# A two-layer transformer block with mixed attention heads and feed-forward network

A Trainium2 kernel in Tile, and a series of changes to it. Each change is traced through the code, then its result is given.

The kernel streams [128, 8, 128] weight units from HBM through six `raw` slots, splits each into a float32r `hi` and its remainder `lo`, and adds three products per 128-row chunk into PSUM banks. `slot` runs one unit and calls `fire` at six phases. The functions registered there with `place` and `at` evacuate earlier banks and run the softmax, top-k, norm and transpose steps of the mixer between the matmuls. The activations stay transposed in `h`, with 16 meta tokens in front of 256 sequence tokens, and per-token norm factors are applied when banks are evacuated. The kernel enters `tc.manual_schedule()`, so each engine's stream follows the written order, while semaphores and slot releases are generated from the tile accesses.

## The inputs

The reference program's inputs, by name, type and shape:

~~~text
x: float32 [1, 256, 1024]
meta: float32 [16, 1024]
rel_bias: float32 [32, 12]
w_in: float32 [2, 1024, 3912]
norm_mix: float32 [2, 1024]
diff_lambda: float32 [2, 4, 32]
diff_norm: float32 [2, 64]
ret_norm: float32 [2, 256]
w_out: float32 [2, 1024, 1024]
norm_ff: float32 [2, 1024]
w_ff1: float32 [2, 1024, 4096]
w_ff2: float32 [2, 4096, 1024]
final_norm: float32 [1024]
~~~

## The kernel

This version passes the check below. Parts that the changes do not touch are left out, as marked.

~~~python
import math
from contextlib import ExitStack
import concourse.bass as bass
import concourse.tile as tile
from concourse import mybir
from concourse._compat import with_exitstack
F = mybir.dt.float32
R = mybir.dt.float32r
AF = mybir.ActivationFunctionType
OP = mybir.AluOpType
AX = mybir.AxisListType
D = 1024
SEQ = 256
NM = 16
T = SEQ + NM
DEPTH = 2
EPS = 1e-6
FILL = 2.0 ** 126
MARK = -3.0e38
TOPK = min(256, SEQ // 4)
NBUCKET = 32
N_IN, N_OUT, N_F1, N_F2 = 31, 8, 32, 32
N_UNITS = N_IN + N_OUT + N_F1 + N_F2
C_ID, C_ONES, C_COS, C_SIN, C_NEG, C_DEC, C_DECM, C_EXP = 0, 128, 256, 528, 800, 1072, 2608, 2880
C_M2, C_M4, C_ALL = 2896, 2928, 2992
P_MIX, P_FF, P_DN, P_RN = 0, 16, 32, 34
P_ALL = 38
PHASES = ("evac", "none", "quarter", "half", "most", "all")
PLACES = {
    "i_head": (33, 34, 36, 40, 46, 45, 52, 46),
    "i_round": (55, 57, 62, 64, 74, 77, 86, 91),
    "i_mask": (94,),
    "b_pair": (70, 87),
    "b_norm": (78, 79, 95, 98),
    "b_keys": (80, 83, 96, 101),
    "b_keys2": (92, 95, 104, 110),
    "a_bias": (96, 98, 107, 113, 131, 132, 140, 145),
    "a_pair": (105, 116, 134, 148),
    "a_norm": (109, 110, 119, 127, 137, 144, 155, 156),
    "a_keys": (117, 122, 127, 138, 145, 154, 163, 168),
    "b_values": (86,),
    "b_meta": (115,),
    "e_wi2": (28,),
    "r_pv": (124, 167),
    "r_norm": (125, 171),
    "r_scale": (129, 179),
# ... lines 47 to 49 left out
    "c_values": (139,),
    "c_meta": (162,),
    "a_meta": (169,),
    "b_first": (91,),
    "b_soft": (74, 84),
    "a_soft": (124, 136),
    "a_pv": (175, 181, 187, 195),
    "factor": (17, 18, 23),
    "block_factors": (27,),
}
AFTER = {
    "e_ki": 24,
    "e_wi": 14,
# ... lines 63 to 79 left out
LAST_FFN = [(1, j) for j in range(4)]
# ... lines 81 to 83 left out
NRAW = 6
POOL_LO = (5, 6, 7, 8, 10, 11, 12, 13, 14, 15, 16, 17, 20, 24, 28, 34, 36)
LATE_LO = (1, 13, 15, 18, 30, 35, 36, 37, 38)
@with_exitstack
def block_kernel(ctx: ExitStack, tc: tile.TileContext, W, hin, cst, onehot, rbe, par, fin, dlam, out):
    nc = tc.nc
    ctx.enter_context(tc.manual_schedule())
    V, S, G, PE = nc.vector, nc.scalar, nc.gpsimd, nc.tensor
    const = ctx.enter_context(tc.tile_pool(name="const", bufs=1))
    wpool = ctx.enter_context(tc.tile_pool(name="wpool", bufs=4))
    ckp = ctx.enter_context(tc.tile_pool(name="ckp", bufs=16))
    work = ctx.enter_context(tc.tile_pool(name="work", bufs=1))
    small = ctx.enter_context(tc.tile_pool(name="small", bufs=3))
    dram = ctx.enter_context(tc.tile_pool(name="dram", bufs=1, space=bass.MemoryType.DRAM))
    pmm = ctx.enter_context(tc.tile_pool(name="pmm", bufs=4, space=bass.MemoryType.PSUM))
    pat = ctx.enter_context(tc.tile_pool(name="pat", bufs=4, space=bass.MemoryType.PSUM))
    def ck(shape, dt, name):
        return ckp.tile(shape, dt, name=name, tag="ck")
    def att():
        return pat.tile([128, 512], F, name="att", tag="att")
    def acc_bank():
        return pmm.tile([128, 512], F, name="mm", tag="mm")
    def wk(shape, name, dt=F):
        return work.tile(shape, dt, name=name)
    def ta(name, shape=(128, T)):
        return work.tile(list(shape), F, name=name, tag="ta", bufs=9)
    def tb(name, shape=(128, 416)):
        return work.tile(list(shape), F, name=name, tag="tb", bufs=7)
    events = {}
    def at(slot, phase, f, *a):
        events.setdefault((slot, phase), []).append((f, a))
    def fire(slot, phase):
        for f, a in events.pop((slot, phase), []):
            f(*a)
    def place(slot, p, f, *a):
        at(slot + p // 6, PHASES[p % 6], f, *a)
    raws, split = {}, {}
    def load(i, parts=1):
        if i >= DEPTH * N_UNITS or i in raws:
            return
        raw = wpool.tile([128, 8, 128], F, name="raw", bufs=NRAW)
        n = 8 // parts
        for a in range(parts):
            nc.sync.dma_start(raw[:, a * n:a * n + n], W[i // N_UNITS, i % N_UNITS][:, a * n:a * n + n])
        raws[i] = raw
    def to_hi(i, parts=1, eng=None):
        if i >= DEPTH * N_UNITS or ("hi", i) in split:
            return
        raw = raws[i]
        hi = wpool.tile([128, 8, 128], R, name="hi")
        n = 8 // parts
        for a in range(parts):
            p = slice(a * n, a * n + n)
            if eng is G:
                G.tensor_scalar(hi[:, p], raw[:, p], 1.0, 0.0, OP.mult, OP.add)
            else:
                S.activation(hi[:, p], raw[:, p], AF.Copy)
        split["hi", i] = hi
    def to_lo(i, parts=1, which=None):
        if which is None and (i >= DEPTH * N_UNITS or ("lo", i) in split):
            return
        raw, hi = raws[i], split["hi", i]
        lo = split["lo", i] if which == 1 else wpool.tile([128, 8, 128], R, name="lo")
        n = 8 // parts
        eng = G if i % N_UNITS in POOL_LO else V
        for a in range(parts) if which is None else (which,):
            p = slice(a * n, a * n + n)
            eng.tensor_tensor(lo[:, p], raw[:, p], hi[:, p].bitcast(F), OP.subtract)
        split["lo", i] = lo
    def mm(ps, wt, xs, ks, first=True, last=True):
        hi, lo = wt
        for j, k in enumerate(ks):
            xh, xl = xs(k)
            PE.matmul(ps, hi[:, k, :], xh, start=first and j == 0, stop=False)
            PE.matmul(ps, hi[:, k, :], xl, start=False, stop=False)
            PE.matmul(ps, lo[:, k, :], xh, start=False, stop=last and j == len(ks) - 1)
    def first_pair(cols, xs):
        ps = acc_bank(), acc_bank()
        wt = [(split.pop(("hi", i)), split.pop(("lo", i))) for i in range(2)]
        for k in range(8):
            for i in range(2):
                mm(ps[i][:, cols[i]], wt[i], xs, (k,), k == 0, k == 7)
            if k == 3:
                to_hi(3)
        for i in range(2):
            for p in PHASES:
                fire(i, p)
            to_hi(i + 3)
            to_lo(i + 2)
            load(i + NRAW + 2)
        return ps
    def slot(i, ps, cols, xs, first=True, last=True, ks=tuple(range(8)), then=None):
        fire(i, "evac")
        fire(i, "none")
        if ps is None:
            ps = acc_bank()
        wt = split.pop(("hi", i)), split.pop(("lo", i))
        mm(ps[:, cols], wt, xs, ks[:2], first, False)
        fire(i, "quarter")
        mm(ps[:, cols], wt, xs, ks[2:4], False, False)
        if then is None:
            if i % N_UNITS != N_IN + 1:
                to_hi(i + 3)
            if i % N_UNITS not in LATE_LO:
                to_lo(i + 2)
            load(i + NRAW + 2)
        fire(i, "half")
        if then is None:
            to_lo(i + 2)
        else:
            then()
        mm(ps[:, cols], wt, xs, ks[4:6], False, False)
        fire(i, "most")
        mm(ps[:, cols], wt, xs, ks[6:], False, last)
        fire(i, "all")
        return ps, wt
    h = const.tile([128, 8, T], F, name="h")
    uh = const.tile([128, 8, T], R, name="uh")
    ul = const.tile([128, 8, T], R, name="ul")
    pr = const.tile([128, P_ALL], F, name="pr")
    cs = const.tile([128, C_ALL], F, name="cs")
    for i in range(2):
        raws[i] = wpool.tile([128, 8, 128], F, name="raw", bufs=NRAW)
    for a in (0, 4):
        for i in range(2):
            nc.scalar.dma_start(raws[i][:, a:a + 4], W[0, i][:, a:a + 4])
    warm = const.tile([128, 1], F, name="warm")
    V.memset(warm, 0.0)
    S.activation(warm, warm, AF.Exp)
    z = const.tile([128, 128], F, name="z")
    G.memset(z, 0.0)
    idle = att()
    for _ in range(12):
        PE.matmul(idle[:, :128], z, z, start=True, stop=True)
    for a in range(0, 8, 2):
        nc.sync.dma_start(h[:, a:a + 2, :], hin[:, a:a + 2, :])
        if a == 0:
            nc.sync.dma_start(pr, par)
    load(2, 2)
    nc.sync.dma_start(cs[:, :C_COS], cst[:, :C_COS])
    nc.sync.dma_start(cs[:, C_NEG:C_DEC], cst[:, C_NEG:C_DEC])
    nc.sync.dma_start(cs[:, C_EXP:], cst[:, C_EXP:])
    ident = cs[:, C_ID:C_ID + 128]
    ones = cs[:, C_ONES:C_ONES + 128]
    cos = cs[:, C_COS:C_COS + T]
    sin = cs[:, C_SIN:C_SIN + T]
    cneg = cs[:, C_NEG:C_NEG + T]
# ... lines 231 to 235 left out
    nb = const.tile([128, 12, T], F, name="nb")
    vbdT = const.tile([128, 8, 128], F, name="vbdT")
    kbdT = const.tile([128, 2, 32], F, name="kbdT")
    kmA = const.tile([128, 4, 32], F, name="kmA")
    kmB = const.tile([128, 2, 64], F, name="kmB")
    smT = const.tile([128, 2, T], F, name="smT")
    ss = const.tile([128, 12], F, name="ss")
    lam = const.tile([128, DEPTH], F, name="lam")
    dns = const.tile([128, DEPTH], F, name="dns")
    linit = [0.8 - 0.6 * math.exp(-0.3 * l) for l in range(DEPTH)]
    sacc = {}
    def norm_in(k, q0, gcol):
        g = pr[:, gcol + k:gcol + k + 1]
        S.activation(uh[:, k, q0:], h[:, k, q0:], AF.Copy, scale=g)
        V.scalar_tensor_tensor(ul[:, k, q0:], h[:, k, q0:], g, uh[:, k, q0:].bitcast(F), OP.mult, OP.subtract)
    def norm_sq(k, q0, eng, part=0):
        if k == 0:
            sacc.clear()
        sq = ta("sq") if part in sacc else tb("sacc", (128, T)) if part else wk([128, T], "sacc")
        S.activation(sq[:, q0:], h[:, k, q0:], AF.Square)
        if part in sacc:
            eng.tensor_tensor(sacc[part][:, q0:], sacc[part][:, q0:], sq[:, q0:], OP.add)
        else:
            sacc[part] = sq
    def token_factor(q0):
        starts = (16, 144, 0) if q0 == 0 else (16, 144)
        n = len(starts)
        ps = att()
        for b, t0 in enumerate(starts):
            for part in range(len(sacc)):
                PE.matmul(ps[:, b:b + 1], sacc[part][:, t0:t0 + 128], ones[:, 0:1],
                          start=part == 0, stop=part == len(sacc) - 1)
        v = small.tile([128, 3], F, name="nv")
        V.tensor_scalar(v[:, :n], ps[:, :n], 1.0 / D, EPS, OP.mult, OP.add)
        r = small.tile([128, 3], F, name="nr")
        G.tensor_tensor(r[:, :n], v[:, :n], nhalf[:, :n], OP.pow)
        return r
    bcast = {}
    def factor_to_rows(s, key, q0, squared):
        def one():
            bcast["r"] = token_factor(q0)
        def two():
            r, dg = bcast["r"], ta("dg")
            bcast["dg"] = dg
            for b in range(2):
                S.activation(dg[:, 16 + 128 * b:144 + 128 * b], ident, AF.Copy, scale=r[:, b:b + 1])
            if q0 == 0:
                S.activation(dg[:, 0:16], ident[:, 0:16], AF.Copy, scale=r[:, 2:3])
        def square():
            pb = att()
            PE.matmul(pb[:, q0:T], ones, sacc[0][:, q0:], start=True, stop=True)
            bc = work.tile([128, T], F, name="bc", bufs=2)
            V.tensor_scalar(bc[:, q0:], pb[:, q0:T], 1.0 / D, EPS, OP.mult, OP.add)
            V.reciprocal(bc[:, q0:], bc[:, q0:])
            bcast[key] = bc
        def three():
            pb = att()
            PE.matmul(pb[:, q0:T], ones, bcast["dg"][:, q0:T], start=True, stop=True)
            bc = work.tile([128, T], F, name="bc", bufs=2)
            S.activation(bc[:, q0:], pb[:, q0:T], AF.Copy)
            bcast[key] = bc
        if squared:
            place(s, AFTER["square"], square)
            return
        for p, f in zip(PLACES["factor"], (one, two, three)):
            place(s, p, f)
    to_hi(0, 2, G)
    split["hi", 1] = wpool.tile([128, 8, 128], R, name="hi")
    for k in range(8):
        norm_in(k, 0, P_MIX)
        if k in (1, 5):
            p = slice(k - 1, k + 3)
            S.activation(split["hi", 1][:, p], raws[1][:, p], AF.Copy)
            for i in range(2):
                to_lo(i, 2, k // 4)
    to_hi(2, 2)
    to_lo(2, 2)
    for k in range(8):
        norm_sq(k, 0, V if k % 2 else G, k % 2)
    for i in range(3, NRAW + 2):
        load(i)
    def late_constants(a, z):
        nc.scalar.dma_start(cs[:, a:z], cst[:, a:z])
    at(14, "half", late_constants, C_COS, C_NEG)
    at(20, "half", late_constants, C_DEC, C_EXP)
    def clear():
        for z in (vbdT, smT[64:128]):
            G.memset(z, 0.0)
        G.memset(ss, 1.0)
    at(4, "none", clear)
    def bias_rows():
        oh = tb("oh", (NBUCKET + 1, 400))
        nc.scalar.dma_start(oh, onehot)
        rb = wk([NBUCKET + 1, 12], "rb")
        nc.scalar.dma_start(rb, rbe)
        dl = tb("dl", (128, DEPTH, 2, 2, 32))
        nc.scalar.dma_start(dl.rearrange("p a b c d -> p (a b c d)"),
                          bass.AP(tensor=dlam.tensor, offset=dlam.offset, ap=[[0, 128], [1, DEPTH * 128]]))
        bcast["oh"], bcast["rb"], bcast["dl"] = oh, rb, dl
    def bias_table():
        ps = att()
        PE.matmul(ps[:12, :400], bcast["rb"], bcast["oh"], start=True, stop=True)
        row = tb("row", (12, 400))
        V.tensor_copy(row, ps[:12, :400])
        bcast["row"] = row
    def bias_write():
        row = bcast["row"]
        scr = dram.tile([32, 12, 400], F, name="scr")
        nc.scalar.dma_start(scr.rearrange("p h c -> h p c"), row[:, None, :].to_broadcast([12, 32, 400]))
        bcast["scr"] = scr[:]
    def bias_read(a, h0, n):
        s = bcast["scr"]
        nc.scalar.dma_start(nb[32 * a:32 * a + 32, h0:h0 + n],
                            bass.AP(tensor=s.tensor, offset=s.offset + 127 - 32 * a + 400 * h0,
                                    ap=[[4799, 32], [400, n], [1, T]]))
    def lambdas():
# ... lines 352 to 355 left out
        sd = small.tile([128, DEPTH, 2], F, name="sd", bufs=1)
# ... lines 357 to 371 left out
    def meta_cols(x):
        return x[:, 0:288].rearrange("p (t c) -> p t c", t=2)[:, :, 0:16]
    def mixer(l):
        b = l * N_UNITS
        q0 = 0 if l == 0 else NM
        first = l == 0
        st = {}
        key = ("bc", l)
        factor_to_rows(b, key, 0, False)
        def block_factors():
            for n, mask in ((2, mask2), (4, mask4)):
                f = small.tile([128, n, 16], F, name="bf%d" % n, bufs=1)
                V.tensor_tensor(f, mask, bcast[key][:, None, 0:16].to_broadcast([128, n, 16]), OP.mult)
                st["bf", n] = f
        def blocks_of(dst, ps, n):
            V.tensor_tensor(dst.rearrange("p (a c) -> p a c", a=n), ps[:, None, 0:16].to_broadcast([128, n, 16]),
                            st["bf", n], OP.mult)
        def e_ki(ps):
            bc = bcast[key]
            f = att()[:, :T]
            k2 = ck([128, 2, T], R, "ki")
            kh, kl = k2[:, 0], k2[:, 1]
            V.tensor_tensor(f[64:128], ps[64:128, :T], bc[64:128], OP.mult)
            V.tensor_tensor(kh[64:128], ps[64:128, :T], bc[64:128], OP.mult)
            S.activation(kh[0:64], f[64:128], AF.Copy)
            for r in (slice(64, 128), slice(0, 64)):
                V.tensor_tensor(kl[r], f[64:128], kh[64:128].bitcast(F), OP.subtract)
            st["ki"] = kh, kl
        def e_wi(ps):
            wiT = wk([8, T], "wiT")
            S.activation(wiT, ps[0:8, :T], AF.Copy, scale=8.0 ** -0.5 * 64.0 ** -0.5)
            st["wiT"] = wiT
        def e_wi2():
            pw = att()
            for t in range(2):
                PE.transpose(pw[:, t * 8:t * 8 + 8], st["wiT"][:, 16 + 128 * t:144 + 128 * t], ident[:8, :8])
            wi = small.tile([128, 2, 8], F, name="wi", bufs=1)
            V.tensor_copy(wi, pw[:, :16].rearrange("p (t h) -> p t h", t=2))
            st["wi"] = wi
        def e_qi(ps, m):
            if m % 2 == 0:
                st["qi", m // 2] = ck([128, 4, T], R, "qi")
            for a in range(2):
                x = st["qi", m // 2][:, 2 * (m % 2) + a]
                r, o = slice(64 * a, 64 * a + 64), slice(64 - 64 * a, 128 - 64 * a)
                S.activation(x[r, NM:], ps[r, NM:T], AF.Copy)
                V.tensor_tensor(x[o, NM:], ps[r, NM:T], x[r, NM:].bitcast(F), OP.subtract)
        def e_mul(ps, name, m, n, n0, scale=None):
            bc = bcast[key]
            if name not in st:
                st[name] = ck([128, n, T], F, name)
            o = st[name][:, m, n0:]
            if scale is None:
                V.tensor_tensor(o, ps[:, n0:T], bc[:, n0:], OP.mult)
                if first:
                    blocks_of(kmA[:, m], ps, 2)
            else:
                V.scalar_tensor_tensor(o, ps[:, n0:T], scale, bc[:, n0:], OP.mult, OP.mult)
        def b_split(ps, name, m, n0, scale):
            if name not in st:
                st[name] = ck([128, 2, T], F, name)
            V.scalar_tensor_tensor(st[name][:, m, n0:], ps[:, n0:T], scale, bcast[key][:, n0:], OP.mult, OP.mult)
            if first and name == "kb":
                blocks_of(kmB[:, m], ps, 4)
        def e_v(ps, name, c0, vs):
            vt = ta("vt")
            S.activation(vt, ps[:, :T], AF.Copy)
            c = 32 * (vs if vs < 4 else vs % 2)
            blocks_of(vbdT[:, vs, c:c + 32], ps, 2)
            st["vt", vs] = vt
        def e_v2(name, c0, vs):
            vt = st.pop(("vt", vs))
            if name not in st:
                st[name] = ck([128, 2, 512], F, name)
            pt = att()
            for t in range(2):
                PE.transpose(pt[:, t * 128:t * 128 + 128], vt[:, 16 + 128 * t:144 + 128 * t], ident)
            for t in range(2):
                S.activation(st[name][:, t, c0:c0 + 128], pt[:, t * 128:t * 128 + 128], AF.Copy,
                             scale=bcast["r"][:, t:t + 1])
        def rot_tables():
            st["cosr"] = wk([128, T], "cosr")
            st["sinr"] = wk([128, T], "sinr")
            V.tensor_tensor(st["cosr"], cos, bcast[key], OP.mult)
            V.tensor_tensor(st["sinr"], sin, bcast[key], OP.mult)
# ... lines 457 to 468 left out
        def e_gate(ps, m):
            if m == 0:
                st["sil"] = ck([128, 2, T], F, "sil")
            x, e = ta("gx"), ta("ge")
            V.tensor_tensor(x[:, q0:], ps[:, q0:T], bcast[key][:, q0:], OP.mult)
            S.activation(e[:, q0:], x[:, q0:], AF.Exp, scale=-1.0)
            st["g", m] = (x, e)
        def e_gate2(m):
            x, e = st.pop(("g", m))
            V.tensor_scalar(e[:, q0:], e[:, q0:], 1.0, None, OP.add)
            V.reciprocal(e[:, q0:], e[:, q0:])
            V.tensor_tensor(st["sil"][:, m, q0:], x[:, q0:], e[:, q0:], OP.mult)
# ... lines 481 to 494 left out
        def i_round(_):
            acc = st["acc"]
            m8 = [small.tile([128, 8], F, name="m8") for _ in range(2)]
            for m, sl in zip(m8, (T0, T1)):
                V.max(m, acc[:, sl])
            for m, sl in zip(m8, (T0, T1)):
                V.match_replace(acc[:, sl], m, acc[:, sl], MARK)
        def i_mask():
            st["mask"] = wk([128, 416], "mask")
            V.tensor_scalar(st["mask"], st["acc"], -2.0e38, FILL, OP.is_ge, OP.mult)
        def softmax_parts(ps, t, bias0, bias1, mn, sm, e=None):
            V.tensor_tensor_reduce(t[:, T0], ps[:, T0], bias0, 1.0, 3.0e38, OP.add, OP.min, mn[:, 0:1])
            V.tensor_tensor_reduce(t[:, T1], ps[:, T1], bias1, 1.0, 3.0e38, OP.add, OP.min, mn[:, 1:2])
            e = t if e is None else e
            S.activation(e[:, T0], t[:, T0], AF.Exp, bias=mn[:, 0:1], scale=-1.0, accum_out=sm[:, 0:1])
            S.activation(e[:, T1], t[:, T1], AF.Exp, bias=mn[:, 1:2], scale=-1.0, accum_out=sm[:, 1:2])
        def to_keys(p, dst):
            pt = att()
            for a, c in enumerate((16, 160, 288)):
                PE.transpose(pt[:, a * 128:a * 128 + 128], p[:, c:c + 128], ident)
            S.activation(dst, pt[:, :384], AF.Copy)
        def meta_softmax(name, plan, q, km, bias):
# ... lines 517 to 519 left out
            def two():
# ... lines 521 to 530 left out
                mn = small.tile([16, 8], F, name="mmn", bufs=1)
# ... lines 532 to 535 left out
            def three():
                t = x["t"]
                sm = small.tile([16, 8], F, name="msm", bufs=1)
                V.tensor_reduce(sm, t, AX.X, OP.add)
                V.reciprocal(sm, sm)
                G.tensor_tensor(t, t, sm[:, :, None].to_broadcast([16, 8, 16]), OP.mult)
                st[name] = t
            for p, f in zip(PLACES[plan], (two, three)):
                place(b, p, f)
        def meta_v(name, vs, n):
            vb = att()
            for i in range(n):
                PE.transpose(vb[:, 128 * i:128 * i + 128], vbdT[:, vs + i, :], ident)
            st[name] = ta("vm", (128, n, 128))
            S.activation(st[name], vb[:, :n * 128].rearrange("p (i c) -> p i c", i=n), AF.Copy)
        def a_bias(hd):
            t = tb("ap")
            G.tensor_tensor(t[:, T0], st["mask"][:, T0], nb[:, hd, 128:272], OP.add)
            G.tensor_tensor(t[:, T1], st["mask"][:, T1], nb[:, hd, :], OP.add)
            st["a", hd] = t
        def a_pair(m):
            banks = [att() for _ in range(2)]
            for sl, c, n in ((T0, 16, 144), (T1, 144, 272)):
                for a, ps in enumerate(banks):
                    r = slice(64 * a, 64 * a + 64)
                    PE.matmul(ps[:, sl], st["qa"][r, m, c:c + 128], st["ka"][r, m, 0:n], start=True, stop=True)
            for a, ps in enumerate(banks):
                hd = 2 * m + a
                t = st["a", hd]
                mn = small.tile([128, 2], F, name="mn")
                sm = small.tile([128, 2], F, name="sm")
                softmax_parts(ps, t, t[:, T0], t[:, T1], mn, sm)
                st["as", hd] = sm
        def a_norm(hd):
            t, sm = st["a", hd], st.pop(("as", hd))
            V.reciprocal(sm, sm)
            for a, sl in enumerate((T0, T1)):
                S.activation(t[:, sl], t[:, sl], AF.Copy, scale=sm[:, a:a + 1])
        def a_keys(hd):
            if hd == 0:
                st["pm"] = wk([128, 2, 8, 16], "pm")
                st["pT"] = []
            if hd % 2 == 0:
                st["pT"].append(ck([128, 2, 384], F, "pT"))
            t = st.pop(("a", hd))
            S.activation(st["pm"][:, :, hd, :], meta_cols(t), AF.Copy)
            to_keys(t, st["pT"][hd // 2][:, hd % 2, :])
        def a_meta():
            pt = att()
            for t in range(2):
                PE.transpose(pt[:, 16 + 128 * t:144 + 128 * t],
                             st["pm"][:, t].rearrange("p h c -> p (h c)"), ident)
            if first:
                PE.transpose(pt[:, 0:16], st["ameta"].rearrange("p h c -> p (h c)"), ident[:16, :16])
            st["pmT"] = wk([128, T], "pmT")
            S.activation(st["pmT"][:, q0:], pt[:, q0:T], AF.Copy)
            st["oh"][0] = ck([128, 4, T], R, "oh0")
            st["ol"][0] = ck([128, 4, T], R, "ol0")
        def a_v(i):
            meta_v(("va", i), i, 1)
        def a_pv(i):
            ps = att()
            vb = st.pop(("va", i))[:, 0, :]
            PE.matmul(ps[:, q0:T], vb, st["pmT"][:, q0:], start=True, stop=False)
            for a in range(2):
                o = slice(64 * a, 64 * a + 64)
                f = slice(128 * i + 64 * a, 128 * i + 64 * a + 64)
                pT = st["pT"][i][:, a, :]
                PE.matmul(ps[o, 144:T], st["va"][:, 1, f], pT[:, 256:384], start=False, stop=False)
                PE.matmul(ps[o, 16:T], st["va"][:, 0, f], pT[:, 0:256], start=False, stop=True)
            oh, ol = st["oh"][0][:, i, q0:], st["ol"][0][:, i, q0:]
            S.activation(oh, ps[:, q0:T], AF.Copy)
            V.tensor_tensor(ol, ps[:, q0:T], oh.bitcast(F), OP.subtract)
        def b_pair(m):
            if m == 0:
                st["oh"] = [None, ck([128, 4, T], R, "oh1")]
                st["ol"] = [None, ck([128, 4, T], R, "ol1")]
            banks = [att(), acc_bank(), att(), acc_bank()]
            for sl, c, n in ((T0, 16, 144), (T1, 144, 272)):
                for g, ps in enumerate(banks):
                    r = slice(32 * g, 32 * g + 32)
                    PE.matmul(ps[:, sl], st["qb"][r, m, c:c + 128], st["kb"][r, m, 0:n], start=True, stop=True)
            for a in range(2):
                hd = 2 * m + a
                mn = small.tile([128, 4], F, name="bmn")
                sm = small.tile([128, 4], F, name="bsm")
                p = [tb("bp") for _ in range(2)]
                for c in range(2):
                    softmax_parts(banks[2 * a + c], p[c], nb[:, 8 + hd, 128:272], nb[:, 8 + hd, :],
                                  mn[:, 2 * c:2 * c + 2], sm[:, 2 * c:2 * c + 2], None if c else banks[2 * a])
                st["b", hd] = (p, sm, banks[2 * a])
        def b_norm(hd):
            p, sm, _ = st["b", hd]
            V.reciprocal(sm, sm)
            V.tensor_scalar(sm[:, 2:4], sm[:, 2:4], lam[:, l:l + 1], None, OP.mult)
            for t, sl in enumerate((T0, T1)):
                G.tensor_scalar(p[1][:, sl], p[1][:, sl], sm[:, 2 + t:3 + t], 0.0, OP.mult, OP.add)
# ... lines 633 to 643 left out
        def b_keys2(hd):
            to_keys(st.pop(("w", hd)), st["wT"][hd // 2][:, hd % 2, :])
        def b_first():
            p4 = st["bmeta"].rearrange("p (h a) c -> p h a c", a=2)
            w = ta("mw", (16, 4, 16))
            V.tensor_scalar(w, p4[:, :, 1, :], lam[:16, l:l + 1], None, OP.mult)
            V.tensor_tensor(w, p4[:, :, 0, :], w, OP.subtract)
            st["bmeta"] = w
        def b_values():
            meta_v("vb", 4, 2)
        def b_meta():
            pt = att()
            for t in range(2):
                PE.transpose(pt[:64, 16 + 128 * t:144 + 128 * t],
                             st["wm"][:, t].rearrange("p h c -> p (h c)"), ident)
            if first:
                PE.transpose(pt[:64, 0:16], st["bmeta"].rearrange("p h c -> p (h c)"), ident[:16, :16])
            S.activation(smT[0:64, 0, q0:], pt[:64, q0:T], AF.Copy)
# ... lines 662 to 672 left out
        def c_values():
            meta_v("vc", 6, 2)
        def c_meta():
            ps = att()
            for i in range(2):
                PE.matmul(ps[32 * i:32 * i + 32, q0:T], kbdT[:, i, :], st["qr"][:, i, q0:],
                          start=True, stop=True)
            V.tensor_tensor(smT[0:64, 1, q0:], ps[0:64, q0:T], decm[0:64, q0:], OP.mult)
        def r_pv(w):
            o = acc_bank()
            om = att() if first else None
            vball = st[("vb", "vc")[w]]
            x4 = st[("wT", "sT")[w]]
            for i in range(2):
                vb = vball[:, i, :]
                for t in range(2):
                    c0 = t * 256 + i * 128
                    PE.matmul(o[:, c0:c0 + 128], smT[:, w, 16 + 128 * t:144 + 128 * t], vb, start=True, stop=False)
                    for a in range(2):
                        hd = 2 * i + a
                        f = slice(256 * w + 64 * hd, 256 * w + 64 * hd + 64)
                        c = slice(c0 + 64 * a, c0 + 64 * a + 64)
                        x = x4[i][:, a, :]
                        PE.matmul(o[:, c], x[:, 128 * t:128 * t + 128], st["vbc"][:, 0, f],
                                  start=False, stop=t == 0 and a == 1)
                        if t:
                            PE.matmul(o[:, c], x[:, 256:384], st["vbc"][:, 1, f], start=False, stop=a == 1)
                if first:
                    PE.matmul(om[:16, i * 128:i * 128 + 128], smT[:, w, 0:16], vb, start=True, stop=True)
            st["o", w] = (o, om)
        def r_norm(w):
            o, om = st["o", w]
            n = 12 if first else 8
            sq = tb("hsq", (128, 512))
            S.activation(sq, o, AF.Square)
            V.tensor_reduce(ss[:, 0:8], sq.rearrange("p (g d) -> p g d", d=64), AX.X, OP.add)
            if first:
                sqm = ta("hsqm", (16, 256))
                S.activation(sqm, om[:16, :256], AF.Square)
                V.tensor_reduce(ss[:16, 8:12], sqm.rearrange("p (g d) -> p g d", d=64), AX.X, OP.add)
            v = small.tile([128, 12], F, name="hv", bufs=1)
            V.tensor_scalar(v[:, :n], ss[:, :n], 1.0 / 64, EPS, OP.mult, OP.add)
            G.tensor_tensor(v[:, :n], v[:, :n], nhalf[:, :n], OP.pow)
            st["r", w] = v
        def r_scale(w):
            o, om = st.pop(("o", w))
            r = st.pop(("r", w))
            on = tb("on", (128, 512))
            V.tensor_tensor(on.rearrange("p (g d) -> p g d", d=64), o.rearrange("p (g d) -> p g d", d=64),
                            r[:, 0:8, None].to_broadcast([128, 8, 64]), OP.mult)
            onm = None
            if first:
                onm = ta("onm", (16, 256))
                V.tensor_tensor(onm.rearrange("p (g d) -> p g d", d=64),
                                om[:16, :256].rearrange("p (g d) -> p g d", d=64),
                                r[:16, 8:12, None].to_broadcast([16, 4, 64]), OP.mult)
            st["on", w] = (on, onm)
        def r_out(w):
            on, onm = st.pop(("on", w))
            for i in range(2):
                pt = att()
                for t in range(2):
                    PE.transpose(pt[:, 16 + 128 * t:144 + 128 * t],
                                 on[:, t * 256 + i * 128:t * 256 + i * 128 + 128], ident)
                if first:
                    PE.transpose(pt[:, 0:16], onm[:, i * 128:i * 128 + 128], ident[:16, :16])
                j = 2 * w + i
                oh, ol = st["oh"][1][:, j, q0:], st["ol"][1][:, j, q0:]
                if w == 0:
                    g = dns[:, l:l + 1]
                    S.activation(oh, pt[:, q0:T], AF.Copy, scale=g)
                    V.scalar_tensor_tensor(ol, pt[:, q0:T], g, oh.bitcast(F), OP.mult, OP.subtract)
                else:
                    f = ta("cf")
                    c = P_RN + 2 * l + i
                    V.scalar_tensor_tensor(f[:, q0:], pt[:, q0:T], pr[:, c:c + 1], st["sil"][:, i, q0:],
                                           OP.mult, OP.mult)
                    S.activation(oh, f[:, q0:], AF.Copy)
                    V.tensor_tensor(ol, f[:, q0:], oh.bitcast(F), OP.subtract)
        units = [("ki",)] + [("qi", m) for m in range(4)]
        units += [("kb", m) for m in range(2)] + [("qb", m) for m in range(2)] + [("vb", m) for m in range(2)]
# ... lines 754 to 768 left out
        def after(i, f, *a):
            place(i, AFTER[f.__name__], f, *a)
        for u, (kind, *m) in enumerate(units):
# ... lines 772 to 785 left out
            elif kind == "ka":
                after(i, e_mul, ps, kind, m, 4, 0)
            elif kind == "qa":
                after(i, e_mul, ps, kind, m, 4, q0, -(64.0 ** -0.5))
            elif kind in ("kb", "qb"):
                after(i, b_split, ps, kind, m, n0, 1.0 if kind == "kb" else -(32.0 ** -0.5))
            elif kind in ("vb", "vc", "va"):
                name = "va" if kind == "va" else "vbc"
                c0 = {"vb": 0, "vc": 256, "va": 0}[kind] + 128 * m
                vs = {"vb": 4, "vc": 6, "va": 0}[kind] + m
                after(i, e_v, ps, name, c0, vs)
                after(i, e_v2, name, c0, vs)
                if kind == "va":
                    after(i, a_v, m)
                    place(b, PLACES["a_pv"][m], a_pv, m)
            elif kind in ("kr", "qr"):
                after(i, e_rot, ps, kind, m, n0)
            else:
                after(i, e_gate, ps, m)
                after(i, e_gate2, m)
        def xs(k):
            return st["oh"][k // 4][:, k % 4, q0:], st["ol"][k // 4][:, k % 4, q0:]
        def e_out(ps, m):
            V.tensor_tensor(h[:, m, q0:], h[:, m, q0:], ps[:, q0:T], OP.add)
        def o_norm(m):
            norm_in(m, q0, P_FF + 8 * l)
            norm_sq(m, q0, G)
        late = []
        def finish():
            for ps, wt, m in late:
                mm(ps[:, q0:T], wt, xs, (3,), False, True)
            to_hi(b + N_IN + 4)
            to_lo(b + N_IN + 4)
            to_hi(b + N_IN + 5)
            load(b + N_IN + NRAW + 4)
        for m in range(8):
            i = b + N_IN + m
            ks = (0, 1, 2, 4, 5, 6, 7) if m < 2 else (0, 1, 2, 4, 5, 6, 7, 3)
            ps, wt = slot(i, None, slice(q0, T), xs, True, m >= 2, ks, finish if m == 2 else None)
            if m < 2:
                late.append((ps, wt, m))
                at(b + N_IN + 3, "evac", e_out, ps, m)
                at(b + N_IN + 3, "half", o_norm, m)
            else:
                after(i, e_out, ps, m)
                place(i, AFTER["o_norm" if m < 7 else "e_out"], o_norm, m)
    def ffn_rows():
        q0, b = NM, N_UNITS + N_IN + N_OUT
        rs, sx, hT, acc = {}, {}, [], {}
        scale = {}
        def factors():
            ps = att()
            for t in range(2):
                PE.matmul(ps[:, t:t + 1], sacc[0][:, 16 + 128 * t:144 + 128 * t], ones[:, 0:1],
                          start=t == 0, stop=t == 1)
            r2 = small.tile([128, 2], F, name="r2", bufs=1)
            V.tensor_scalar(r2, ps[:, :2], 1.0 / D, EPS, OP.mult, OP.add)
            V.reciprocal(r2, r2)
            scale["r2"] = r2
        def rows(t, a):
            if a == 0:
                hT.append(ck([128, 1024], F, "hT"))
            pt = att()
            for m in range(4):
                PE.transpose(pt[:, 128 * m:128 * m + 128], h[:, 4 * a + m, 16 + 128 * t:144 + 128 * t], ident)
            S.activation(hT[t][:, 512 * a:512 * a + 512], pt, AF.Copy)
        def gains():
            g = ck([128, 1024], F, "fg")
            nc.sync.dma_start(g, bass.AP(tensor=fin.tensor, offset=fin.offset, ap=[[0, 128], [1, D]]))
            scale["g"] = g
        def e_relu(ps, n):
            r = ta("fr")
            S.activation(r[:, q0:], ps[:, q0:T], AF.Relu)
            V.tensor_tensor(r[:, q0:], r[:, q0:], r[:, q0:], OP.mult)
            rs[n] = r
        def e_split(n):
            if n % 4 == 0:
                sx[n // 4] = ck([128, 4, T], R, "sh"), ck([128, 4, T], R, "sl")
            r = rs.pop(n)
            hi, lo = (x[:, n % 4, q0:] for x in sx[n // 4])
            S.activation(hi, r[:, q0:], AF.Copy)
            V.tensor_tensor(lo, r[:, q0:], hi.bitcast(F), OP.subtract)
        def pairs(wt, k, t, which, cols=(slice(0, 512), slice(512, 1024))):
            xh, xl = (x[:, k % 4, 16 + 128 * t:144 + 128 * t] for x in sx[k // 4])
            w = [x.rearrange("p a c -> p (a c)") for x in wt]
            for x, part in {"hi": ((xh, 0), (xl, 0)), "lo": ((xh, 1),)}[which]:
                for c in cols:
                    a, b = divmod(c.start, 512)
                    PE.matmul(acc[t, a][:, b:b + c.stop - c.start], x, w[part][:, c],
                              start=k == 0 and x is xh and part == 0, stop=k == 31 and part == 1 and c.stop % 512 == 0)
# ... lines 876 to 894 left out
        ms = small.tile([128, 6], F, name="ms", bufs=1)
        def last(t):
# ... lines 897 to 908 left out
            v = small.tile([128, 1], F, name="nv")
# ... lines 910 to 914 left out
            r = small.tile([128, 1], F, name="nr")
# ... lines 916 to 963 left out
    def ffn(l):
# ... lines 965 to 969 left out
        def e_relu(ps, n):
            r = ta("fr")
            S.activation(r[:, q0:], ps[:, q0:T], AF.Relu)
            V.tensor_tensor(r[:, q0:], r[:, q0:], r[:, q0:], OP.mult)
            rs[n] = r
        def e_split(n):
            if n % 4 == 0:
                sh.append(ck([128, 4, T], R, "sh"))
                sl.append(ck([128, 4, T], R, "sl"))
            r = rs.pop(n)
            hi, lo = sh[n // 4][:, n % 4, q0:], sl[n // 4][:, n % 4, q0:]
            S.activation(hi, r[:, q0:], AF.Copy)
            V.tensor_tensor(lo, r[:, q0:], hi.bitcast(F), OP.subtract)
        def e_ff(ps, m):
            t = ta("ft")
            V.tensor_tensor(t[:, q0:], ps[:, q0:T], bcast[key][:, q0:], OP.mult)
            V.tensor_tensor(h[:, m, q0:], h[:, m, q0:], t[:, q0:], OP.add)
        def f_norm(m):
            norm_in(m, q0, P_MIX + 8 * (l + 1))
            norm_sq(m, q0, G)
        ps = None
        for j in range(64):
# ... lines 992 to 994 left out
            else:
                m, kq = divmod(j - 32, 4)
                def xs(k):
                    a = 2 * kq + k // 4
                    return sh[a][:, k % 4, q0:], sl[a][:, k % 4, q0:]
# ... lines 1000 to 1011 left out
def _constants(np):
# ... lines 1013 to 1018 left out
    c[:, C_COS:C_COS + T] = np.tile(cos, (4, 1))
# ... lines 1020 to 1025 left out
        def g(d):
            return np.where(d >= 0, np.exp(lg[hd] * np.maximum(d, 0)) * 0.125, 0.0)
# ... lines 1028 to 1046 left out
def _columns(np):
    sizes = (512, 512, 512, 512, 64, 8, 256, 256, 256, 256, 256, 256, 256)
    off = np.concatenate([[0], np.cumsum(sizes)])
    qa, ka, va, qi, ki, wi, qb, kb, vb, qc, kc, vc, gc = [np.arange(off[i], off[i + 1]) for i in range(13)]
    pad = np.full(56, -1)
    return np.concatenate([wi, pad, ki, qi, kb, qb, vb, ka, qa, vc, kc, qc, gc, va])
def _layout(np, inputs):
    a = {k: np.asarray(v) for k, v in inputs.items()}
    cols = _columns(np)
    def blocks(w):
        k, m = w.shape[0] // 1024, w.shape[1] // 128
        return w.reshape(k, 8, 128, m, 128).transpose(3, 0, 2, 1, 4).reshape(m * k, 128, 8, 128)
# ... lines 1059 to 1067 left out
    W = np.ascontiguousarray(np.stack(units))
    hcat = np.concatenate([a["meta"], a["x"][0]], 0)
    hin = np.ascontiguousarray(hcat.T.reshape(8, 128, T).transpose(1, 0, 2))
    def col(v):
        return v.reshape(-1, 128).T
    par = np.ascontiguousarray(np.concatenate(
        [col(a["norm_mix"].reshape(-1)), col(a["norm_ff"].reshape(-1))]
        + [np.tile(a["diff_norm"][l], 2)[:, None] for l in range(DEPTH)]
# ... lines 1076 to 1081 left out
def kernel(**inputs):
# ... lines 1083 to 1087 left out
    args = [nc.dram_tensor(n, v.shape, mybir.dt.from_np(v.dtype), kind="ExternalInput").ap()
            for n, v in arrays.items()]
    o = nc.dram_tensor("out_0_dram", (SEQ, D), F, kind="ExternalOutput").ap()
# ... lines 1091 to 1095 left out
~~~

## The check

Each version is built for the chip and then run in the instruction-level simulator with its race detector on. The run must end, and the outputs must be finite and agree with the reference within bounds. A version can fail by a data race (a PSUM bank conflict among them), a semaphore race, a deadlock, NaN or inf, wrong values, a read of memory that it has not written, or a refusal by the build. The simulator fills memory that was never written with NaN and refuses most reads of bytes that still belong to an earlier tile. Tile gives a tile its slot at its first write; tiles of one tag take their slots in the order in which the code first writes them, while other ready work may be reordered; a deadlock over slots is found when the kernel is built.

## Change 1, to the kernel above

~~~diff
--- before.py
+++ after.py
@@ -35,9 +35,9 @@
     "b_keys": (80, 83, 96, 101),
     "b_keys2": (92, 95, 104, 110),
     "a_bias": (96, 98, 107, 113, 131, 132, 140, 145),
-    "a_pair": (105, 116, 134, 148),
-    "a_norm": (109, 110, 119, 127, 137, 144, 155, 156),
-    "a_keys": (117, 122, 127, 138, 145, 154, 163, 168),
+    "a_pair": (115, 147),
+    "a_norm": (119, 120, 122, 126, 151, 152, 154, 156),
+    "a_keys": (124, 126, 128, 138, 157, 159, 163, 168),
     "b_values": (86,),
     "b_meta": (115,),
     "e_wi2": (28,),
@@ -554,13 +554,13 @@
             G.tensor_tensor(t[:, T1], st["mask"][:, T1], nb[:, hd, :], OP.add)
             st["a", hd] = t
         def a_pair(m):
-            banks = [att() for _ in range(2)]
+            banks = [att(), acc_bank(), att(), acc_bank()]
             for sl, c, n in ((T0, 16, 144), (T1, 144, 272)):
                 for a, ps in enumerate(banks):
-                    r = slice(64 * a, 64 * a + 64)
-                    PE.matmul(ps[:, sl], st["qa"][r, m, c:c + 128], st["ka"][r, m, 0:n], start=True, stop=True)
+                    r, j = slice(64 * (a % 2), 64 * (a % 2) + 64), 2 * m + a // 2
+                    PE.matmul(ps[:, sl], st["qa"][r, j, c:c + 128], st["ka"][r, j, 0:n], start=True, stop=True)
             for a, ps in enumerate(banks):
-                hd = 2 * m + a
+                hd = 4 * m + a
                 t = st["a", hd]
                 mn = small.tile([128, 2], F, name="mn")
                 sm = small.tile([128, 2], F, name="sm")
~~~

The change makes `a_pair` process four heads per call instead of two, with score banks from both `att()` and `acc_bank()`, and moves the calls of `a_pair`, `a_norm` and `a_keys`. Two things are to be checked: whether each bank's `j` and `r` select the rows of head `hd`, and whether the `sm` tiles live between `a_pair` and `a_norm` fit the `bufs=3` slots of `small`.

In `a_pair(m)` the index `a` runs from 0 to 3, `r` starts at row `64 * (a % 2)`, `j` is `2 * m + a // 2`, and the head is `hd = 4 * m + a`. Head `hd` lies in chunk `hd // 2` and half `hd % 2`. Halving 4m + a gives 2m + a // 2 with remainder a % 2, so rows and head agree.

Each head takes a tile `sm`, first written by the Exp with `accum_out=sm[:, 0:1]` and kept in `st["as", hd]`. Only `a_norm(hd)` pops it, and its last reader there is `S.activation(t[:, sl], t[:, sl], AF.Copy, scale=sm[:, a:a + 1])`. Heads 0, 1 and 2 fill the 3 slots of tag `sm`, and head 3's Exp needs a fourth.

`tc.manual_schedule()` keeps the written order, and the Trainium skill's page "PSUM — Partial Sum Buffer" calls ScalarE's queue strict FIFO. The copies of `a_norm` for heads 0 to 2 stand behind head 3's Exp on that queue. The Exp waits for a slot that only those copies release, and they wait for the Exp.

Verdict: it deadlocks.

Result: the version deadlocked.

~~~text
DeadlockException: Deadlock detected!
Tile sm_1223 (needed by I-1226, InstActivation from kernel.py::509) is waiting for a slot of tag 'sm' (without tag= or offset=, a tile's tag is its name) of pool 'small' (bufs=3); all of that tag's slots are held by sm_1205, sm_1211, sm_1217.
Tile raw_1288 (needed by I-1289, InstDMACopy from kernel.py::127) is waiting for a slot of tag 'raw' (without tag= or offset=, a tile's tag is its name) of pool 'wpool' (bufs=6); all of that tag's slots are held by raw_1025, raw_1085, raw_1129, raw_1167, raw_1245, raw_943.
If the tiles on a line above must be live at the same time, raise bufs= for their tag or give some of them another tag.
  line 1091, in kernel: with tile.TileContext(nc) as tc:
~~~

## Change 2, to the kernel above

~~~diff
--- before.py
+++ after.py
@@ -258,7 +258,7 @@
         else:
             sacc[part] = sq
     def token_factor(q0):
-        starts = (16, 144, 0) if q0 == 0 else (16, 144)
+        starts = (0, 128, 144) if q0 == 0 else (16, 144)
         n = len(starts)
         ps = att()
         for b, t0 in enumerate(starts):
@@ -278,9 +278,9 @@
             r, dg = bcast["r"], ta("dg")
             bcast["dg"] = dg
             for b in range(2):
-                S.activation(dg[:, 16 + 128 * b:144 + 128 * b], ident, AF.Copy, scale=r[:, b:b + 1])
+                V.tensor_scalar(dg[:, q0 + 128 * b:q0 + 128 * b + 128], ident, r[:, b:b + 1], None, OP.mult)
             if q0 == 0:
-                S.activation(dg[:, 0:16], ident[:, 0:16], AF.Copy, scale=r[:, 2:3])
+                V.tensor_scalar(dg[:, 256:272], ident[:, 112:128], r[:, 2:3], None, OP.mult)
         def square():
             pb = att()
             PE.matmul(pb[:, q0:T], ones, sacc[0][:, q0:], start=True, stop=True)
@@ -300,18 +300,15 @@
         for p, f in zip(PLACES["factor"], (one, two, three)):
             place(s, p, f)
     to_hi(0, 2, G)
-    split["hi", 1] = wpool.tile([128, 8, 128], R, name="hi")
     for k in range(8):
         norm_in(k, 0, P_MIX)
-        if k in (1, 5):
-            p = slice(k - 1, k + 3)
-            S.activation(split["hi", 1][:, p], raws[1][:, p], AF.Copy)
-            for i in range(2):
-                to_lo(i, 2, k // 4)
-    to_hi(2, 2)
-    to_lo(2, 2)
+        if k in (1, 3):
+            to_lo(0, 2, k // 2)
+    to_hi(1, 2, G)
+    to_lo(1, 2)
     for k in range(8):
         norm_sq(k, 0, V if k % 2 else G, k % 2)
+    to_hi(2)
     for i in range(3, NRAW + 2):
         load(i)
     def late_constants(a, z):
~~~

The change makes `token_factor` cover tokens from 0, 128 and 144 when `q0` is 0, builds `dg` on the vector engine, and rearranges the first weight splits. Two things are to be checked: whether every reader of `bcast["r"]`, `e_v2` included, pairs its rows with the tokens that column now holds, and whether the `hi` and `lo` of unit 2 exist before its slot pops them.

`mixer` calls `factor_to_rows(b, key, 0, False)`, so in both layers column 0 of `bcast["r"]` now holds tokens 0 to 127, column 1 tokens 128 to 255, and column 2 tokens 144 to 271. `two` follows this: `dg[:, 256:272]` takes `ident[:, 112:128]` with column 2, whose rows 112 to 127 are tokens 256 to 271. `e_v2` does not follow. It transposes `vt[:, 16 + 128 * t:144 + 128 * t]`, so row p is token 16 + 128t + p, and scales by `bcast["r"][:, t:t + 1]`, whose row p is token 128t + p. Every row that `e_v2` writes gets the factor of the token 16 places earlier, and tokens 16 to 31 get those of the 16 meta tokens.

For unit 2, `to_hi(2)` runs in the prologue. `first_pair` calls `to_lo(i + 2)` with i = 0, which makes its `lo` before slot 2 pops both. Four `hi` tiles, units 0 to 3, fit `bufs=4`. That place holds, but the values in `vbc` and `va` carry wrong scales into every output.

Verdict: it gives wrong values.

Result: the version gave wrong values.

~~~text
output 0 (1, 256, 1024): relative error 4.932e-02 (under 2e-2 is asked for); farthest at (0, 100, 169): 4.517929553985596 for 2.726579189300537
~~~

## Change 3, to the kernel above

~~~diff
--- before.py
+++ after.py
@@ -160,11 +160,22 @@
     def first_pair(cols, xs):
         ps = acc_bank(), acc_bank()
         wt = [(split.pop(("hi", i)), split.pop(("lo", i))) for i in range(2)]
-        for k in range(8):
-            for i in range(2):
-                mm(ps[i][:, cols[i]], wt[i], xs, (k,), k == 0, k == 7)
-            if k == 3:
+        order = [(i, k, p) for i in range(2) for p in (0, 1) for k in (0, 1)]
+        order += [(i, k, 2) for i in range(2) for k in (0, 1)]
+        order += [(i, k, p) for k in (2, 3) for i in range(2) for p in range(3)] + [None]
+        order += [(i, k, p) for k in (4, 5) for p in (0, 1) for i in range(2)]
+        order += [(i, k, 0) for k in (6, 7) for i in range(2)] + [(0, k, 2) for k in (4, 5, 6, 7)]
+        order += [(i, k, 1) for k in (6, 7) for i in range(2)] + [(1, k, 2) for k in (4, 5, 6, 7)]
+        last = {i: [o for o in order if o and o[0] == i][-1] for i in range(2)}
+        begun = set()
+        for o in order:
+            if o is None:
                 to_hi(3)
+                continue
+            i, k, p = o
+            PE.matmul(ps[i][:, cols[i]], wt[i][p // 2][:, k, :], xs(k)[p % 2],
+                      start=i not in begun, stop=o == last[i])
+            begun.add(i)
         for i in range(2):
             for p in PHASES:
                 fire(i, p)
@@ -202,25 +213,24 @@
     ul = const.tile([128, 8, T], R, name="ul")
     pr = const.tile([128, P_ALL], F, name="pr")
     cs = const.tile([128, C_ALL], F, name="cs")
-    for i in range(2):
-        raws[i] = wpool.tile([128, 8, 128], F, name="raw", bufs=NRAW)
-    for a in (0, 4):
-        for i in range(2):
-            nc.scalar.dma_start(raws[i][:, a:a + 4], W[0, i][:, a:a + 4])
     warm = const.tile([128, 1], F, name="warm")
     V.memset(warm, 0.0)
     S.activation(warm, warm, AF.Exp)
     z = const.tile([128, 128], F, name="z")
     G.memset(z, 0.0)
     idle = att()
-    for _ in range(12):
+    for _ in range(10):
         PE.matmul(idle[:, :128], z, z, start=True, stop=True)
+    raws[0] = wpool.tile([128, 8, 128], F, name="raw", bufs=NRAW)
     for a in range(0, 8, 2):
         nc.sync.dma_start(h[:, a:a + 2, :], hin[:, a:a + 2, :])
         if a == 0:
             nc.sync.dma_start(pr, par)
-    load(2, 2)
+        if a < 4:
+            nc.sync.dma_start(raws[0][:, 2 * a:2 * a + 4], W[0, 0][:, 2 * a:2 * a + 4])
+    load(1, 2)
     nc.sync.dma_start(cs[:, :C_COS], cst[:, :C_COS])
+    load(2)
     nc.sync.dma_start(cs[:, C_NEG:C_DEC], cst[:, C_NEG:C_DEC])
     nc.sync.dma_start(cs[:, C_EXP:], cst[:, C_EXP:])
     ident = cs[:, C_ID:C_ID + 128]
~~~

The change reorders the matmuls of `first_pair`, cuts the warm-up matmuls to ten, and moves the loads of the first two weight units to the sync queue. Two things are to be checked: whether every product of `first_pair` is issued once, with `start` only on the first matmul into each bank, and whether every part of `raws[0]` and `raws[1]` is loaded before the splits read it.

`order` holds 8 + 4 entries for chunks 0 and 1, 12 for chunks 2 and 3, and 8 + 8 + 8 for chunks 4 to 7. That is 48 distinct triples, equal to 2 units times 8 chunks times 3 products. `wt[i][p // 2]` with `xs(k)[p % 2]` gives hi·xh, hi·xl and lo·xh, the three of `mm`. `start=i not in begun` is true for (0, 0, 0) and (1, 0, 0) alone. The two `acc_bank()` tiles are 512 fp32 wide, one bank each; by the Trainium skill's page "PSUM — Partial Sum Buffer" a first matmul clears bits in its own bank only, so neither group disturbs the other.

`raws[0]` gets chunks 0 to 3 at a = 0 and 4 to 7 at a = 2. `load(1, 2)` brings both halves of unit 1, and `load(2)` all of unit 2. These tiles are recorded before `to_hi(0, 2, G)`, so the splits wait for the transfers. On the sync queue they stand in front of loads 6 and 7, which need a freed `raw` slot. The `idle` bank is never read, so ten warm-up matmuls serve.

Verdict: it passes the check.

Result: the version passed the check.

## Change 4, on top of change 3

~~~diff
--- before.py
+++ after.py
@@ -35,9 +35,9 @@
     "b_keys": (80, 83, 96, 101),
     "b_keys2": (92, 95, 104, 110),
     "a_bias": (96, 98, 107, 113, 131, 132, 140, 145),
-    "a_pair": (105, 116, 134, 148),
-    "a_norm": (109, 110, 119, 127, 137, 144, 155, 156),
-    "a_keys": (117, 122, 127, 138, 145, 154, 163, 168),
+    "a_pair": (115, 147),
+    "a_norm": (119, 120, 122, 126, 151, 152, 154, 156),
+    "a_keys": (124, 126, 128, 138, 157, 159, 163, 168),
     "b_values": (86,),
     "b_meta": (115,),
     "e_wi2": (28,),
@@ -213,24 +213,25 @@
     ul = const.tile([128, 8, T], R, name="ul")
     pr = const.tile([128, P_ALL], F, name="pr")
     cs = const.tile([128, C_ALL], F, name="cs")
+    for i in range(2):
+        raws[i] = wpool.tile([128, 8, 128], F, name="raw", bufs=NRAW)
+    for a in (0, 4):
+        for i in range(2):
+            nc.scalar.dma_start(raws[i][:, a:a + 4], W[0, i][:, a:a + 4])
     warm = const.tile([128, 1], F, name="warm")
     V.memset(warm, 0.0)
     S.activation(warm, warm, AF.Exp)
     z = const.tile([128, 128], F, name="z")
     G.memset(z, 0.0)
     idle = att()
-    for _ in range(10):
+    for _ in range(12):
         PE.matmul(idle[:, :128], z, z, start=True, stop=True)
-    raws[0] = wpool.tile([128, 8, 128], F, name="raw", bufs=NRAW)
     for a in range(0, 8, 2):
         nc.sync.dma_start(h[:, a:a + 2, :], hin[:, a:a + 2, :])
         if a == 0:
             nc.sync.dma_start(pr, par)
-        if a < 4:
-            nc.sync.dma_start(raws[0][:, 2 * a:2 * a + 4], W[0, 0][:, 2 * a:2 * a + 4])
-    load(1, 2)
+    load(2, 2)
     nc.sync.dma_start(cs[:, :C_COS], cst[:, :C_COS])
-    load(2)
     nc.sync.dma_start(cs[:, C_NEG:C_DEC], cst[:, C_NEG:C_DEC])
     nc.sync.dma_start(cs[:, C_EXP:], cst[:, C_EXP:])
     ident = cs[:, C_ID:C_ID + 128]
@@ -564,13 +565,13 @@
             G.tensor_tensor(t[:, T1], st["mask"][:, T1], nb[:, hd, :], OP.add)
             st["a", hd] = t
         def a_pair(m):
-            banks = [att() for _ in range(2)]
+            banks = [att(), acc_bank(), att(), acc_bank()]
             for sl, c, n in ((T0, 16, 144), (T1, 144, 272)):
                 for a, ps in enumerate(banks):
-                    r = slice(64 * a, 64 * a + 64)
-                    PE.matmul(ps[:, sl], st["qa"][r, m, c:c + 128], st["ka"][r, m, 0:n], start=True, stop=True)
+                    r, j = slice(64 * (a % 2), 64 * (a % 2) + 64), 2 * m + a // 2
+                    PE.matmul(ps[:, sl], st["qa"][r, j, c:c + 128], st["ka"][r, j, 0:n], start=True, stop=True)
             for a, ps in enumerate(banks):
-                hd = 2 * m + a
+                hd = 4 * m + a
                 t = st["a", hd]
                 mn = small.tile([128, 2], F, name="mn")
                 sm = small.tile([128, 2], F, name="sm")
~~~

The change returns the first two weight loads to the scalar queue, restores twelve warm-up matmuls, and makes `a_pair` process four heads per call, with its followers moved. Two things are to be checked: whether the four `sm` tiles of one `a_pair` can all get slots of `small` before `a_norm` releases any, and whether both halves of `raws[0]` and `raws[1]` are loaded before the splits read them.

`a_pair` now loops over four banks and takes one `sm` per head from `small`, which has `bufs=3`. The first write of each is the Exp in `softmax_parts` with `accum_out=sm[:, 0:1]`, on the scalar engine. The tile then stays in `st["as", hd]` until `a_norm(hd)` pops it, inverts it and uses it as `scale` in two scalar copies. No `a_norm` is called inside the loop, so heads 0, 1 and 2 hold all three slots when head 3's Exp asks for one. A slot comes free only after the copies of `a_norm` for head 0, 1 or 2. Those are written later, `tc.manual_schedule()` keeps that order, and the Trainium skill's page "TensorE: Matmul & The Clock Gate" states that the scalar queue is strict FIFO. The Exp waits for copies that stand behind it, and the build finds the circle.

The loads hold. For `a` in (0, 4) and both units, `raws[i][:, a:a + 4]` is fetched on the scalar queue, covering chunks 0 to 7 of each before `to_hi(0, 2, G)`. `load(2, 2)` covers unit 2.

Verdict: it deadlocks.

Result: the version deadlocked.

~~~text
DeadlockException: Deadlock detected!
Tile sm_1223 (needed by I-1226, InstActivation from kernel.py::520) is waiting for a slot of tag 'sm' (without tag= or offset=, a tile's tag is its name) of pool 'small' (bufs=3); all of that tag's slots are held by sm_1205, sm_1211, sm_1217.
Tile raw_1288 (needed by I-1289, InstDMACopy from kernel.py::127) is waiting for a slot of tag 'raw' (without tag= or offset=, a tile's tag is its name) of pool 'wpool' (bufs=6); all of that tag's slots are held by raw_1025, raw_1085, raw_1129, raw_1167, raw_1245, raw_943.
If the tiles on a line above must be live at the same time, raise bufs= for their tag or give some of them another tag.
  line 1102, in kernel: with tile.TileContext(nc) as tc:
~~~

## Change 5, to the kernel above

~~~diff
--- before.py
+++ after.py
@@ -53,7 +53,7 @@
     "b_first": (91,),
     "b_soft": (74, 84),
     "a_soft": (124, 136),
-    "a_pv": (175, 181, 187, 195),
+    "a_pv": (181, 194),
     "factor": (17, 18, 23),
     "block_factors": (27,),
 }
@@ -239,6 +239,7 @@
     kmA = const.tile([128, 4, 32], F, name="kmA")
     kmB = const.tile([128, 2, 64], F, name="kmB")
     smT = const.tile([128, 2, T], F, name="smT")
+    om16 = const.tile([128, 256], F, name="om16")
     ss = const.tile([128, 12], F, name="ss")
     lam = const.tile([128, DEPTH], F, name="lam")
     dns = const.tile([128, DEPTH], F, name="dns")
@@ -319,7 +320,7 @@
     at(14, "half", late_constants, C_COS, C_NEG)
     at(20, "half", late_constants, C_DEC, C_EXP)
     def clear():
-        for z in (vbdT, smT[64:128]):
+        for z in (vbdT, smT[64:128], om16):
             G.memset(z, 0.0)
         G.memset(ss, 1.0)
     at(4, "none", clear)
@@ -593,19 +594,22 @@
             st["ol"][0] = ck([128, 4, T], R, "ol0")
         def a_v(i):
             meta_v(("va", i), i, 1)
-        def a_pv(i):
-            ps = att()
-            vb = st.pop(("va", i))[:, 0, :]
-            PE.matmul(ps[:, q0:T], vb, st["pmT"][:, q0:], start=True, stop=False)
-            for a in range(2):
-                o = slice(64 * a, 64 * a + 64)
-                f = slice(128 * i + 64 * a, 128 * i + 64 * a + 64)
-                pT = st["pT"][i][:, a, :]
-                PE.matmul(ps[o, 144:T], st["va"][:, 1, f], pT[:, 256:384], start=False, stop=False)
-                PE.matmul(ps[o, 16:T], st["va"][:, 0, f], pT[:, 0:256], start=False, stop=True)
-            oh, ol = st["oh"][0][:, i, q0:], st["ol"][0][:, i, q0:]
-            S.activation(oh, ps[:, q0:T], AF.Copy)
-            V.tensor_tensor(ol, ps[:, q0:T], oh.bitcast(F), OP.subtract)
+        def a_pv(g):
+            banks = {i: att() for i in (2 * g, 2 * g + 1)}
+            for i, ps in banks.items():
+                r = slice(32 * i, 32 * i + 32)
+                PE.matmul(ps[:, q0:T], st.pop(("va", i))[r, 0, :], st["pmT"][r, q0:], start=True, stop=False)
+            for i, ps in banks.items():
+                for a in range(2):
+                    o = slice(64 * a, 64 * a + 64)
+                    f = slice(128 * i + 64 * a, 128 * i + 64 * a + 64)
+                    pT = st["pT"][i][:, a, :]
+                    PE.matmul(ps[o, 144:T], st["va"][:, 1, f], pT[:, 256:384], start=False, stop=False)
+                    PE.matmul(ps[o, 16:T], st["va"][:, 0, f], pT[:, 0:256], start=False, stop=True)
+            for i, ps in banks.items():
+                oh, ol = st["oh"][0][:, i, q0:], st["ol"][0][:, i, q0:]
+                S.activation(oh, ps[:, q0:T], AF.Copy)
+                V.tensor_tensor(ol, ps[:, q0:T], oh.bitcast(F), OP.subtract)
         def b_pair(m):
             if m == 0:
                 st["oh"] = [None, ck([128, 4, T], R, "oh1")]
@@ -683,22 +687,24 @@
             om = att() if first else None
             vball = st[("vb", "vc")[w]]
             x4 = st[("wT", "sT")[w]]
-            for i in range(2):
-                vb = vball[:, i, :]
-                for t in range(2):
+            vb = vball.rearrange("p i c -> p (i c)")
+            for t in range(2):
+                PE.matmul(o[:, 256 * t:256 * t + 256], smT[:, w, 16 + 128 * t:144 + 128 * t], vb,
+                          start=True, stop=False)
+                for i in range(2):
                     c0 = t * 256 + i * 128
-                    PE.matmul(o[:, c0:c0 + 128], smT[:, w, 16 + 128 * t:144 + 128 * t], vb, start=True, stop=False)
                     for a in range(2):
                         hd = 2 * i + a
                         f = slice(256 * w + 64 * hd, 256 * w + 64 * hd + 64)
                         c = slice(c0 + 64 * a, c0 + 64 * a + 64)
                         x = x4[i][:, a, :]
                         PE.matmul(o[:, c], x[:, 128 * t:128 * t + 128], st["vbc"][:, 0, f],
-                                  start=False, stop=t == 0 and a == 1)
+                                  start=False, stop=t == 0 and i == 1 and a == 1)
                         if t:
-                            PE.matmul(o[:, c], x[:, 256:384], st["vbc"][:, 1, f], start=False, stop=a == 1)
-                if first:
-                    PE.matmul(om[:16, i * 128:i * 128 + 128], smT[:, w, 0:16], vb, start=True, stop=True)
+                            PE.matmul(o[:, c], x[:, 256:384], st["vbc"][:, 1, f],
+                                      start=False, stop=i == 1 and a == 1)
+            if first:
+                PE.matmul(om[:, 0:256], smT[:, w, 0:128], vb, start=True, stop=True)
             st["o", w] = (o, om)
         def r_norm(w):
             o, om = st["o", w]
@@ -722,8 +728,8 @@
                             r[:, 0:8, None].to_broadcast([128, 8, 64]), OP.mult)
             onm = None
             if first:
-                onm = ta("onm", (16, 256))
-                V.tensor_tensor(onm.rearrange("p (g d) -> p g d", d=64),
+                onm = om16
+                V.tensor_tensor(onm[:16].rearrange("p (g d) -> p g d", d=64),
                                 om[:16, :256].rearrange("p (g d) -> p g d", d=64),
                                 r[:16, 8:12, None].to_broadcast([16, 4, 64]), OP.mult)
             st["on", w] = (on, onm)
@@ -734,8 +740,6 @@
                 for t in range(2):
                     PE.transpose(pt[:, 16 + 128 * t:144 + 128 * t],
                                  on[:, t * 256 + i * 128:t * 256 + i * 128 + 128], ident)
-                if first:
-                    PE.transpose(pt[:, 0:16], onm[:, i * 128:i * 128 + 128], ident[:16, :16])
                 j = 2 * w + i
                 oh, ol = st["oh"][1][:, j, q0:], st["ol"][1][:, j, q0:]
                 if w == 0:
@@ -797,7 +801,8 @@
                 after(i, e_v2, name, c0, vs)
                 if kind == "va":
                     after(i, a_v, m)
-                    place(b, PLACES["a_pv"][m], a_pv, m)
+                    if m % 2:
+                        place(b, PLACES["a_pv"][m // 2], a_pv, m // 2)
             elif kind in ("kr", "qr"):
                 after(i, e_rot, ps, kind, m, n0)
             else:
@@ -813,14 +818,14 @@
         late = []
         def finish():
             for ps, wt, m in late:
-                mm(ps[:, q0:T], wt, xs, (3,), False, True)
+                mm(ps[:, q0:T], wt, xs, (2, 3), False, True)
             to_hi(b + N_IN + 4)
             to_lo(b + N_IN + 4)
             to_hi(b + N_IN + 5)
             load(b + N_IN + NRAW + 4)
         for m in range(8):
             i = b + N_IN + m
-            ks = (0, 1, 2, 4, 5, 6, 7) if m < 2 else (0, 1, 2, 4, 5, 6, 7, 3)
+            ks = (0, 1, 4, 5, 6, 7) if m < 2 else (0, 1, 4, 5, 6, 7, 2, 3)
             ps, wt = slot(i, None, slice(q0, T), xs, True, m >= 2, ks, finish if m == 2 else None)
             if m < 2:
                 late.append((ps, wt, m))
~~~

The change pairs the `a_pv` calls with 32-row meta matmuls, merges the meta matmuls of `r_pv`, keeps `onm` in `om16`, edits `r_out`, and defers chunks 2 and 3 to `finish`. Two things are to be checked: whether the 32-row slices of `("va", i)` and `pmT` hold every nonzero meta term, and whether every column of `pt` that `r_out` reads has been written when `q0` is 0.

`e_v` writes block `vs` of `vbdT` at columns 32·vs to 32·vs + 31 for `vs` below 4, and `clear` zeroes the rest. After the transpose in `meta_v`, `("va", i)` is nonzero only in rows 32i to 32i + 31. In `pmT` those rows are heads 2i and 2i + 1 with 16 meta keys each. The slice `r` therefore keeps every nonzero term.

In `r_out` each `pt = att()` is written by two transposes, to columns 16 to 143 and 144 to 271. The diff deletes the third writer, `PE.transpose(pt[:, 0:16], ...)`. In layer 0 `q0` is 0, and with w = 0 `S.activation(oh, pt[:, q0:T], AF.Copy, scale=g)` reads columns 0 to 271. Columns 0 to 15 have no writer in this tile. The four `att` slots have been reused many times by then, for one by `to_keys`, which fills columns 0 to 383, so those bytes still belong to an earlier tile and the read is refused. A chip would be harmed too: `onm` reaches no reader, and the meta tokens take stale PSUM.

Verdict: it reads memory that it has not written, or goes out of bounds.

Result: the version read memory that it had not written, or went out of bounds.

~~~text
RuntimeError: Attempt to read data for psum tensor att_1533 (id: 72) accessed memory that's potentially conflicting with
  - att_1426 (line 103, id: 67)
~~~
